# A change to a kernel

A Trainium2 kernel in raw Bass. Each change is traced through the code before it is run; then its result is given, and at the end why.

## The inputs

From the reference program:

~~~python
D_MODEL = 2048
BATCH = 1
SEQ = 256
DEPTH = 1
EPS = 1e-6
SSD_WIDTH = D_MODEL // 2
SSD_HEAD_DIM = 64
SSD_HEADS = SSD_WIDTH // SSD_HEAD_DIM
SSD_GROUPS = 2
SSD_STATE = 128
SSD_CONV = 4
SSD_CHUNK = 128
ATT_WIDTH = D_MODEL - SSD_WIDTH
ATT_HEAD_DIM = 128
ATT_HEADS = ATT_WIDTH // ATT_HEAD_DIM
ATT_KV_HEADS = 4
IDX_HEADS = 16
IDX_HEAD_DIM = 64
IDX_TOPK_MAX = 256
Q_BLOCK = 128
D_FF = 4 * D_MODEL
MIX_WIDTH = SSD_WIDTH + ATT_WIDTH
DT_COL_SCALE = 0.1
N_Z = SSD_WIDTH
N_BC = SSD_GROUPS * SSD_STATE
CONV_CH = SSD_WIDTH + 2 * N_BC
N_DT = SSD_HEADS
N_Q = ATT_HEADS * ATT_HEAD_DIM
N_KV = ATT_KV_HEADS * ATT_HEAD_DIM
N_QI = IDX_HEADS * IDX_HEAD_DIM
N_KI = IDX_HEAD_DIM
N_WI = IDX_HEADS
IN_SIZES = (N_Z, CONV_CH, N_DT, N_Q, N_KV, N_KV, N_QI, N_KI, N_WI)
IN_WIDTH = N_Z + CONV_CH + N_DT + N_Q + 2 * N_KV + N_QI + N_KI + N_WI
N_MIXERS = 4
FOX_HEADS = 16
FOX_HEAD_DIM = D_MODEL // FOX_HEADS
LRU_WIDTH = 2688
LRU_BLOCKS = 16
CONV_WIDTH = 4
LRU_C = 8.0
def setup_inputs(seed=0):
    out = dict(first_inputs(seed))
    for name, value in second_inputs(seed + 1).items():
        if name != "x":
            out[name + "_2"] = value
    return out
def setup_inputs(seed=0):
    import zlib
    import numpy as np
    out = dict(_drawn_inputs(seed))
    spreads = {}
    factors = {'conv_b': 6.945,
     'g_ssd': 12.521,
     'g_q': 8.0,
     'g_k': 8.0,
     'g_kidx': 4.6,
     'g_mlp': 3.274,
     'fox_b_f_2': 24.48,
     'norm_g_2': 8.0}
    for name, (base, spread) in spreads.items():
        noise = np.random.default_rng([zlib.crc32(name.encode()), seed]).standard_normal(out[name].shape)
        drawn = base * np.exp(spread * noise) if base else spread * noise
        out[name] = __import__('jax').numpy.asarray(drawn.astype(out[name].dtype))
    for name, factor in factors.items():
        out[name] = (out[name] * factor).astype(out[name].dtype)
    return out
~~~

## The kernel

This version passes the check below. Parts that the changes do not touch are left out, as marked.

~~~python
from contextlib import ExitStack
import concourse.bass as bass
from concourse import mybir
P = 128
TOK = 256
NT = TOK // P
D = 2048
KT = D // P
EPS = 1e-6
NEG = -1e30
SSD_W, HEADS_S, HD_S, GROUPS, STATE, TAPS = 1024, 16, 64, 2, 128, 4
HPG = HEADS_S // GROUPS
# ... lines 13 to 26 left out
W_SMALL = W_KW + HEADS_S
HEADS_F = 16
# ... lines 29 to 31 left out
DOWN = D // 512
HT = HALF // P
# ... lines 34 to 39 left out
UNITS = (3, 6, 8, 11, 14)
# ... lines 41 to 46 left out
AX = mybir.AxisListType.X
SCALE = HD ** -0.5
PARAMS = TAPS * 12 + 14
def hybrid_then_fox(nc, x, g_mix, w_in, conv_w, conv_b, dt_bias, a_log, d_skip, g_ssd, g_q, g_k,
# ... lines 51 to 53 left out
    with ctx:
        def sem(name):
            return ctx.enter_context(nc.semaphore(name))
        def sb(name, shape, dt=F32):
            return ctx.enter_context(nc.sbuf_tensor(name, shape, dt))
        ident = sb("ident", [P, P])
        junk = sb("junk", [P, 512], BF16)
        ssq = sb("ssq", [P, NT, 4])
        gT = sb("gT", [P, 4 * KT])
        rstd = sb("rstd", [P, 6, NT])
        def lined_up(at):
            return -(-at // LINE) * LINE
        arena = lined_up(nc.sbuf_base)
        def region(start, *layers):
            end = start
            for layer in layers:
                at = start
                for name, shape, dt in layer:
                    T[name] = nc.alloc_sbuf_tensor_at(name, shape, dt, offset=at)
                    size = 2 if dt == BF16 else 4
                    for n in shape[1:]:
                        size *= n
                    at += -(-size // 32) * 32
                end = max(end, at)
            assert end <= nc.sbuf_usable_end
            return end
        T = {}
        def combinations(start, at, n):
            low = region(start, [("CH" + at, [P, n, 4, P], F32R)])
# ... lines 83 to 94 stand in the diff
        at = region(arena, [("SM", [P, NT, W_SMALL], F32), ("VB", [P, 3 * HEADS_S + HD_I], F32),
                            ("PR", [PARAMS + 3 * KT, P], F32), ("PC", [P, PARAMS], F32),
# ... lines 97 to 104 left out
        low = region(at, [("NHm", [P, KT, W_SMALL], F32R)])
        region(low, [("NRm", [P, KT, W_SMALL], F32)], [("NLm", [P, KT, W_SMALL], F32R)])
        at = region(at3, [("RCm", [P, TOK], F32), ("SMT", [W_SMALL, TOK], F32)], [("XDD", [P, SSD_W], F32)],
                    [("ST", [P, GROUPS, 512], F32)])
        at = region(at, [("U", [P, CONV_CH // P, TAPS - 1 + TOK], F32)],
                    [("Q", [P, NT, HEADS_A * HD], F32), ("K", [P, NT, KV_A * HD], F32)],
                    [("Z", [P, NT, SSD_W], F32)])
        at = region(at, [("QI", [P, HEADS_I // 2, TOK], F32), ("R", [P, 2, 512], F32)],
                    [("QT", [P, HEADS_A, TOK], F32), ("KTt", [P, KV_A, TOK], F32)])
        at = region(at, [("KI2", [P, NT, 2 * HD_I], F32), ("KIT", [P, TOK], F32), ("SC", [P, 3 * P], F32),
                         ("WK", [P, TOK], F32), ("GT", [P, TOK], F32), ("EQ", [P, TOK], F32),
                         ("CS", [P, TOK], F32), ("M8", [P, 8], F32)],
                    [("Lm", [P, 4, 3 * P], F32), ("V", [P, NT, KV_A * HD], F32)])
        combinations(arena, "b", 4)
        at = region(arena, [("HB", [P, NT, D], F32)], [("FQ", [P, HEADS_F, TOK], F32)])
        low = region(at, [("hh", [P, HT, TOK], F32R), ("hl", [P, HT, TOK], F32R), ("RB", [P, 2, 512], F32)])
        combinations(low, "g", 1)
        region(at, [("G1", [P, D], F32)])
        at = region(at, [("FK", [P, HEADS_F, TOK], F32)])
        low = region(at, [("NHf", [P, KT, HEADS_F], F32R)])
        region(low, [("NRf", [P, KT, HEADS_F], F32)], [("NLf", [P, KT, HEADS_F], F32R)])
        low = region(at, [("FV", [P, NT, D], F32), ("PTf", [P, HEADS_F, 3 * P], F32)])
# ... lines 127 to 137 left out
        HB, FQ, hh, hl, RB, FK, G1, FV, PTf = (T[n] for n in "HB FQ hh hl RB FK G1 FV PTf".split())
# ... lines 139 to 141 left out
        FST, G = T["FST"], T["G"]
# ... lines 143 to 145 left out
        bank = [ctx.enter_context(nc.psum_tensor(f"bank{i}", [P, 512], F32)) for i in range(8)]
        acc = [[bank[0], bank[1]], [bank[2], bank[3]]]
# ... lines 148 to 151 left out
        chunk_used = sem("chunk_used")
        acc_freed = [[sem(f"acc_freed{p}{b}") for b in range(2)] for p in range(2)]
# ... lines 154 to 174 left out
        mixed_part = sem("mixed_part")
        mixed_sums = sem("mixed_sums")
        mixed_high = sem("mixed_high")
# ... lines 178 to 183 left out
        sum_ready = sem("sum_ready")
        ssq_ready = sem("ssq_ready")
        var_ready = sem("var_ready")
# ... lines 187 to 189 left out
        piece_landed = [sem(f"piece_landed{k}") for k in range(KT)]
# ... lines 191 to 193 left out
        xh_ready = sem("xh_ready")
# ... lines 195 to 201 left out
        tail_summed = sem("tail_summed")
        tail_squared = sem("tail_squared")
# ... lines 204 to 209 stand in the diff
            "oh_ready", "fqk_part", "fqk_ready", "conv_start", "conv_done", "silu_done",
            "dt_a", "dt_b", "adt_ready", "decay_in", "m_ready",
# ... lines 212 to 218 left out
        FOX = [("fq", 0), ("fk", D)]
# ... lines 220 to 223 left out
        B_WIN, O_WIN = 0, 0
# ... lines 225 to 231 left out
        B_FOX, O_FOX = B_M1 + 2 * B_HALF, O_M1 + O_HALF + O_DOWN[1] + DOWN
        def fox_acc(n):
            return O_FOX + (2 * n - (1 if n else 0) if n <= 8 else 7 + n)
        B_FOUT, O_FOUT = B_FOX + len(FOX), fox_acc(len(FOX))
        B_M2, O_M2 = B_FOUT + DOWN, O_FOUT + DOWN
# ... lines 237 to 242 left out
        PHASES = {b: (1, 1) for b in narrow_chunks}
        PHASES.update((b, (3, 0)) for b in wide_chunks)
# ... lines 245 to 250 left out
        def slot(buffer, b, j):
            high, low = PHASES.get((b, j), PHASES.get(b, (0, 0)))
# ... lines 253 to 307 left out
        def after_slot(b, s):
            return 4 * b + s + 1
        def score_heads(g):
# ... lines 311 to 317 stand in the diff
        def wait_full(eng, name):
            b, n = uses[name]
# ... lines 320 to 323 left out
        def wait_free(eng, name):
            b, n = uses[name]
            if n:
                eng.wait_ge(side_free[b], n)
        def full(ins, name):
            ins.then_inc(side_full[uses[name][0]], 1)
# ... lines 330 to 338 left out
        def _(sp):
# ... lines 340 to 392 left out
            def x_part(i, c0, width):
                cols = slice(c0, c0 + width)
# ... lines 395 to 423 left out
            for t in range(NT):
                for q in range(4):
                    cols = slice(512 * q, 512 * q + 512)
# ... lines 427 to 431 left out
        def split(b, j):
            return 4 * b + j - 3
# ... lines 434 to 493 left out
        def _(act):
            order = [0]
            def after(ins):
                order[0] += 1
                ins.then_inc(act_order, 1)
                act.wait_ge(act_order, order[0])
            def hi(b, j):
                act.wait_ge(raw_landed[j], landed(b, j))
                act.activation(slot(wh, b, j), slot(raw, b, j), ACT.Copy).then_inc(hi_ready, 1)
            def std(name_in, n_in, name_out, dst, src):
                act.wait_ge(name_in, n_in)
                act.activation(dst, src, ACT.Sqrt).then_inc(name_out, 1)
            def take_quarter(m, q):
                if m == 1:
                    act.wait_ge(chunk_used, 4 * (B_WOUT + DOWN - 1) + q + 1)
                for n in (2 * q, 2 * q + 1):
                    take_pair(m, n)
            def take_pair(m, n):
                wait_full(act, ("xt", m, n))
                for i in range(2):
                    k = 2 * n + i
                    ins = act.activation(XH[:, k, :], side_bank(("xt", m, n))[:, i * TOK:(i + 1) * TOK], ACT.Copy,
                                         scale=gT[:, m * KT + k:m * KT + k + 1])
                ins.then_inc(xh_ready, 1)
            def root(m, n):
                std(var_ready, n, std_ready, rstd[:, m, :], rstd[:, m, :])
            def late_norm(m, b):
                hi(b, 0)
                if m == 1:
                    take_quarter(m, 2)
                hi(b, 1)
                squares(m - 1, 3)
                hi(b, 2)
                take_quarter(m, 3)
            def square_sums(which, q, src):
                act.wait_ge(ssq_ready, 4 * which + q + 1)
                after(act.activation(junk[:, :], src[0], ACT.Square, accum_out=ssq[:, 0, q:q + 1]))
                act.activation(junk[:, :], src[1], ACT.Square, accum_out=ssq[:, 1, q:q + 1]).then_inc(ssq_ready, 1)
            def squares(which, q):
                if which == 2:
                    act.wait_ge(chunk_used, 4 * (B_FOUT + q) + 4)
                    square_sums(which, q, [acc[(O_FOUT + q) % 2][t][:, :] for t in range(NT)])
                else:
                    act.wait_ge(sum_ready, 4 * (which - which // 3) + q + 1)
                    src = HB if which == 4 else X
                    square_sums(which, q, [src[:, t, 512 * q:512 * q + 512] for t in range(NT)])
# ... lines 540 to 549 left out
            def take(kind, o, n, b):
# ... lines 551 to 569 left out
                act.activation(dst, src[0:dst.shape[0], 0:dst.shape[1]], ACT.Copy, scale=rows_root)\
                   .then_inc(acc_freed[o % 2][1], 1)
            def mlp(b0, o0, u0, which):
                m = 3 if which == 4 else 1
                def pair_slot(b, s):
                    if s in UNITS:
                        i = unit(m, UNITS.index(s))
# ... lines 577 to 583 stand in the diff
                    act.wait_ge(chunk_used, 4 * b + 4)
                    for k in range(2):
                        act.wait_ge(hl_ready, 2 * u + k + 1)
                        act.activation(RB[:, k, :], acc[o % 2][k][:, :], ACT.Relu).then_inc(acc_freed[o % 2][k], 1)
                def part(u, o, b, j):
                    act.wait_ge(chunk_used, 4 * b + j + 1)
                    for k in range(2):
                        act.wait_ge(hl_ready, 2 * u + k + 1)
                        act.activation(RB[:, k, TOK:], acc[o % 2][k][:, TOK:], ACT.Copy).then_inc(part_ready, 1)
# ... lines 593 to 599 left out
                def hidden(j, half, n, b):
                    if j >= 2:
                        if half == 0 and n == 0:
                            return
                        u, e, wide, tile = up_acc(half, n), 1, False, 4 * n
                    else:
# ... lines 606 to 608 left out
                        u, e, wide, tile = up_acc(half, n + 1) - 1, 3, half == 0 and n == 0, 4 * n + 2
                        if wide:
                            tile = 4 * n
# ... lines 612 to 631 stand in the diff
                        od = o0 + O_HALF + O_DOWN[1]
                        for s in range(SLOTS):
# ... lines 634 to 636 left out
                        hi(b + UP + 4, 0)
                        act.wait_ge(chunk_used, after_slot(b + UP, UNITS[-1]))
                        act.activation(RB[:, 0, :], acc[od % 2][0][:, :], ACT.Copy)\
                           .then_inc(acc_freed[od % 2][0], 1)
# ... lines 641 to 662 left out
            def first_squares(q):
                act.wait_ge(x_landed[2 * q], 16)
                act.wait_ge(x_landed[2 * q + 1], 16)
                for t in range(NT):
                    ins = act.activation(junk[:, :], X[:, t, 512 * q:512 * q + 512], ACT.Square,
                                         accum_out=ssq[:, t, q:q + 1])
                    if t < NT - 1 or q < 3:
                        after(ins)
                if q == 3:
                    ins.then_inc(ssq_ready, 1)
            act.dma_start(GR[:, :], g_mix[0].rearrange("(k p) -> k p", p=P)).then_inc(gmix_landed, 16)
            wait_full(act, "gmix")
            free(act.activation(gT[:, 0:KT], side_bank("gmix")[:, 0:KT], ACT.Copy), "gmix")
            wait_emptied(act, "gmix")
            for n in range(8):
                if n == 0:
                    piece(0)
                take_pair(0, n)
# ... lines 681 to 688 stand in the diff
                act.activation(T[:, 2, :], T[:, 1, :], ACT.Exp).then_inc(told, 1)
                act.wait_ge(asked, 2)
                act.activation(T[:, 4, :], T[:, 3, :], ACT.Ln).then_inc(told, 1)
            def narrow_hi(m):
                h, came, l = narrow[m]
                act.wait_ge(narrow_landed, 48 if m else 32)
                act.activation(h[:, :, :], came[:, :, :], ACT.Copy).then_inc(narrow_high, 1)
# ... lines 696 to 727 left out
            def gated_squares(g):
                act.wait_ge(step["y_ready"], g + 1)
                for t in range(NT):
                    act.activation(junk[:, :], Y[:, t, 512 * g:512 * g + 512], ACT.Square,
                                   accum_out=SQS[:, 56 + 2 * t + g:57 + 2 * t + g]).then_inc(step["yss_ready"], 1)
# ... lines 733 to 908 left out
            for n in range(DOWN):
                for j in range(4):
                    if n or j >= 2:
                        hi(B_FOUT + n, j)
# ... lines 913 to 915 left out
                        fox_high(j + 4)
                    if n and j == 1:
# ... lines 918 to 930 stand in the diff
                act.wait_ge(tail_summed, t + 1)
                act.activation(junk[:, :], HB[:, t, 1536:], ACT.Square, accum_out=ssq[:, t, 3:4])\
# ... lines 933 to 935 left out
                act.activation(rstd[:, 5, t:t + 1], rstd[:, 5, t:t + 1], ACT.Sqrt).then_inc(tail_root, 1)
        @block.vector
        def _(dve):
            order = [0]
            def after(ins):
                order[0] += 1
                ins.then_inc(dve_order, 1)
                dve.wait_ge(dve_order, order[0])
            def lo(b, j):
                dve.wait_ge(hi_ready, split(b, j))
                dve.tensor_tensor(slot(wl, b, j), slot(raw, b, j), slot(wh, b, j).bitcast(F32), ALU.subtract)\
                   .then_inc(lo_ready, 1)
            def low_xt(name, n, sem_n):
                dve.wait_ge(xh_ready, sem_n)
                bk = side_bank(name)[:, :]
                dst = slice(2 * n, 2 * n + 2)
                ins = dve.tensor_tensor(XL[:, dst, :], bk.rearrange("p (k t) -> p k t", k=2),
                                        XH[:, dst, :].bitcast(F32), ALU.subtract)
                free(ins, name)
            def mean_square(m, n_ssq):
                dve.wait_ge(ssq_ready, n_ssq)
                after(dve.tensor_reduce(rstd[:, m, :], ssq[:, :, :], AX, ALU.add))
                return dve.tensor_scalar(rstd[:, m, :], rstd[:, m, :], 1.0 / D, EPS, ALU.mult, ALU.add)
            def inverse_square(m, n_ssq):
                after(mean_square(m, n_ssq))
                after(dve.reciprocal(rstd[:, m, :], rstd[:, m, :]))
            def inverse_root(m, n):
                dve.wait_ge(std_ready, n)
                dve.reciprocal(rstd[:, m, :], rstd[:, m, :]).then_inc(step["rs_ready"], 1)
                dve.wait_ge(step["rs_ready"], n)
            def low_pair(m, n):
                dve.wait_ge(xh_ready, (0, 12, 20, 36)[m] + n + 1)
                dve.wait_ge(gains_ready, 1)
                for i in range(2):
                    k = 2 * n + i
                    ins = dve.scalar_tensor_tensor(out=XL[:, k, :],
# ... lines 972 to 977 stand in the diff
                    low_pair(m, n)
            def late_norm(m, b, o):
                lo(b, 0)
                if m == 1:
                    low_quarter(m, 2)
                add_panel(o, b - 1, 3, X, rstd[:, 1, :] if m == 2 else None)
# ... lines 984 to 1004 left out
            def add_panel(o, b, q, dst, scale=None, first=False):
                dve.wait_ge(chunk_used, 4 * b + 4)
                cols = slice(512 * q, 512 * q + 512)
                for t in range(NT):
# ... lines 1009 to 1011 left out
                    elif scale is not None:
                        ins = dve.scalar_tensor_tensor(out=dst[:, t, cols], in0=src, scalar=scale[:, t:t + 1],
                                                       in1=dst[:, t, cols], op0=ALU.mult, op1=ALU.add)
                    else:
                        ins = dve.tensor_tensor(dst[:, t, cols], src, dst[:, t, cols], ALU.add)
# ... lines 1017 to 1047 left out
            def attn_logits(a, h, L, M, st):
# ... lines 1049 to 1054 left out
                bk, s0 = side_bank(("S", a, h)), 4 * (h % 4)
# ... lines 1056 to 1070 left out
            def attn_low(h):
                dve.wait_ge(step["oh_ready"], h + 1)
                ins = dve.tensor_tensor(XL[:, 8 + h, :], side_bank(("O", 0, h))[:, 0:TOK],
                                        XH[:, 8 + h, :].bitcast(F32), ALU.subtract)
                free(ins, ("O", 0, h))
            def mlp(b0, o0, u0, dst, m):
# ... lines 1077 to 1093 left out
                def low(u, tile, wide):
# ... lines 1095 to 1100 left out
                def hidden(j, half, n):
                    if j >= 2:
                        if half == 0 and n == 0:
                            return
                        u, wide, tile = up_acc(half, n), False, 4 * n
                    else:
# ... lines 1107 to 1109 left out
                        u, wide = up_acc(half, n + 1) - 1, half == 0 and n == 0
# ... lines 1111 to 1123 left out
                def combos_sums(i, u):
# ... lines 1125 to 1135 left out
                    dve.tensor_tensor(cs[:, 3, :], a12, cs[:, 1, :], ALU.subtract).then_inc(comb_sums, 1)
                def combos_low(i):
                    cs, ch, cl = combos(m, i)
                    dve.wait_ge(comb_high, unit(m, i) + 1)
                    dve.tensor_tensor(cl, cs, ch.bitcast(F32), ALU.subtract).then_inc(comb_low, 1)
                def pair_slot(b, s):
                    j = s % 4
                    if s not in UNITS:
                        lo(b + s // 4, j)
                        return
                    i = UNITS.index(s)
# ... lines 1147 to 1163 stand in the diff
                    return dve.scalar_tensor_tensor(out=d, in0=src, scalar=scale[:, t:t + 1], in1=d,
                                                    op0=ALU.mult, op1=ALU.add)
                def products(b, o):
                    r0, r1 = RB[:, 0, :], RB[:, 1, :]
                    q6, q7, p5 = acc[o % 2][1], acc[(o + 1) % 2][0], acc[(o + 1) % 2][1]
                    c = 6 * (m // 3)
                    dve.wait_ge(chunk_used, after_slot(b, UNITS[-1]))
                    dve.wait_ge(acc_freed[o % 2][0], o // 2 + 1)
                    dve.tensor_tensor(r1, q6[:, :], r0, ALU.subtract).then_inc(acc_freed[o % 2][1], 1)
                    add(0, 0, r0).then_inc(pair_part, 1)
                    dve.wait_ge(acc_freed[o % 2][1], o // 2 + 1)
                    dve.wait_ge(pair_part, c + 1)
                    dve.tensor_tensor(r0, r1, p5[:, :], ALU.subtract).then_inc(pair_part, 1)
# ... lines 1177 to 1184 left out
                def direct(b):
                    c = 6 * (m // 3)
                    dve.wait_ge(chunk_used, 4 * (b + 4))
                    dve.wait_ge(pair_part, c + 4)
                    dve.tensor_tensor(RB[:, 0, :], side[2][:, :], RB[:, 1, :], ALU.subtract).then_inc(pair_part, 1)
# ... lines 1190 to 1195 left out
                    for q in range(2):
                        dve.engine_nop().then_inc(sum_ready, 1)
                for half in range(2):
# ... lines 1199 to 1205 stand in the diff
                        for s in range(SLOTS):
                            pair_slot(b + UP, s)
                            if s < 2:
                                hidden(s, half, UP)
                            if s == (UNITS[0] + 1):
                                combos_low(NU - 1)
                        lo(b + UP + 4, 0)
# ... lines 1213 to 1276 left out
            def step_sizes():
                T = DTS
# ... lines 1279 to 1290 left out
            def score_add(g):
                t, per, hs = score_heads(g)
                wait_emptied(dve, ("score", g))
                for i in range(per):
# ... lines 1295 to 1298 left out
                    else:
                        ins = dve.scalar_tensor_tensor(out=SC[:, ctr(t)], in0=src, scalar=w, in1=SC[:, ctr(t)],
# ... lines 1301 to 1345 left out
            def conv_rest(i):
                dve.wait_ge(step["conv_start"], i + 1)
                for j in range(1, TAPS):
                    ins = dve.scalar_tensor_tensor(out=XC[:, i, :], in0=U[:, i, j:j + TOK],
# ... lines 1350 to 1407 left out
            def gated(g):
                cols = slice(512 * g, 512 * g + 512)
# ... lines 1410 to 1414 left out
            def gated_norm(g):
                for t in range(NT):
                    cols = slice(512 * g, 512 * g + 512)
# ... lines 1418 to 1485 left out
            def fox_logs():
                narrow_rows(2)
                dve.wait_ge(fb_landed, 16)
                T = FS
# ... lines 1490 to 1543 left out
            for n in range(8):
                for i in range(2):
                    k = 2 * n + i
                    dve.wait_ge(xh_ready, n + 1)
                    ins = dve.scalar_tensor_tensor(out=XL[:, k, :],
                                                   in0=side_bank(("xt", 0, n))[:, i * TOK:(i + 1) * TOK],
                                                   scalar=gT[:, k:k + 1], in1=XH[:, k, :].bitcast(F32),
                                                   op0=ALU.mult, op1=ALU.subtract)
                    if i == 0:
                        ins.then_inc(opening_low, 1)
                    else:
# ... lines 1555 to 1560 stand in the diff
                for j in range(4):
                    ahead(lo, B_WIN, 4 * n + j + 1)
                    if prev and j == (1 if prev[0] == "z" else 0):
                        take(*prev)
                    mix_side(4 * n + j)
                prev = (kind, O_WIN + n, seen.get(kind, 0), B_WIN + n)
# ... lines 1567 to 1599 left out
            for n, (kind, col) in enumerate(FOX):
                for j in range(4):
                    ahead(lo, B_FOX, 4 * n + j + 1)
# ... lines 1603 to 1605 left out
                    if j == 0 and prev and not 2 <= n <= 8:
                        take(*prev)
                prev = (kind, fox_acc(n), seen.get(kind, 0), B_FOX + n)
# ... lines 1609 to 1629 stand in the diff
                cols = slice(512 * q, 512 * q + 512)
                for t in range(NT):
                    ins = dve.tensor_tensor(HB[:, t, cols], HB[:, t, cols], G[:, cols], ALU.mult)
# ... lines 1633 to 1635 left out
            lo(B_FOUT, 1)
            for n in range(2, 6):
                fox_low(n)
            for n in range(DOWN):
                for j in range(4):
                    if n or j >= 2:
                        lo(B_FOUT + n, j)
                    if n == 0 and j >= 2:
                        fox_low(j + 4)
# ... lines 1645 to 1663 stand in the diff
            tail = slice(1536, 2048)
            for t in range(NT):
                if t == 0:
                    dve.wait_ge(first_tokens, 1)
                else:
                    dve.wait_ge(chunk_used, 4 * B_END)
                dve.scalar_tensor_tensor(out=HB[:, t, tail], in0=acc[o % 2][t][:, :], scalar=rstd[:, 3, t:t + 1],
                                         in1=HB[:, t, tail], op0=ALU.mult, op1=ALU.add).then_inc(tail_summed, 1)
                mine = rstd[:, 5, t:t + 1]
                dve.wait_ge(ssq_ready, 20)
                dve.wait_ge(tail_squared, t + 1)
                after(dve.tensor_reduce(mine, ssq[:, t, :], AX, ALU.add))
                dve.tensor_scalar(mine, mine, 1.0 / D, EPS, ALU.mult, ALU.add).then_inc(tail_mean, 1)
# ... lines 1677 to 1684 left out
                for q in range(4):
                    cols = slice(512 * q, 512 * q + 512)
# ... lines 1687 to 1689 left out
        def _(pe):
            def acc_wait(o, n=None):
                n = o // 2 if n is None else n
                if not (isinstance(n, int) and n == 0):
                    for t in range(2):
                        pe.wait_ge(acc_freed[o % 2][t], n)
            def rows(b, j, o_par, first, last, k0, h=XH, l=XL, tokens=range(NT), used=chunk_used):
                pe.wait_ge(lo_ready, split(b, j))
                for kk in range(4):
                    for t in tokens:
                        o = acc[o_par][t][:, :]
                        sh, sl = (z[:, k0 + kk, t * P:(t + 1) * P] for z in (h, l))
                        mh, ml = (slot(z, b, j)[:, kk, :] for z in (wh, wl))
                        pe.matmul(o, sh, mh, start=first and kk == 0, stop=False)
                        pe.matmul(o, sh, ml, start=False, stop=False)
                        mm = pe.matmul(o, sl, mh, start=False, stop=last and kk == 3)
                if used is not None:
                    mm.then_inc(used, 1)
            def cols(b, j, o_par, first, last, k0):
# ... lines 1709 to 1712 left out
            def half_cols(b, o):
                for j in range(4):
# ... lines 1715 to 1718 left out
                    for kk in range(8):
                        k = 8 * e + kk
                        at = 256 * (kk % 2)
                        for f in range(2):
                            bk = acc[x % 2][f]
# ... lines 1724 to 1739 left out
            def warm(n, bk=acc[1][1]):
                for i in range(n):
                    pe.transpose(bk[:, 0:P], ident[:, :], ident[:, :])
            def turn_first(n):
                pe.wait_ge(x_landed[n], 16)
                turn_pair(0, n)
            def opening_panel():
# ... lines 1747 to 1750 left out
                warm(6)
                for k in range(KT):
                    if k % 2:
                        wait_emptied(pe, ("xt", 0, k // 2))
                    else:
                        pe.wait_ge(opening_low, k // 2 + 1)
                    pe.wait_ge(piece_low, k + 1)
# ... lines 1758 to 1765 stand in the diff
                    turn_pair(m, n)
            def turn_pair(m, n):
                wait_free(pe, ("xt", m, n))
                bk = side_bank(("xt", m, n))
                for i in range(4):
                    k, t = 2 * n + i // 2, i % 2
                    mm = pe.transpose(bk[:, i * P:(i + 1) * P], X[:, t, k * P:(k + 1) * P], ident[:, :])
                full(mm, ("xt", m, n))
            def first_panel(form, m, b, o, plan={}):
                for j in range(4):
                    if j == 0:
                        acc_wait(o)
                    wait_emptied(pe, ("xt", m, 2 * j))
                    wait_emptied(pe, ("xt", m, 2 * j + 1))
                    form(b, j, o % 2, j == 0, j == 3, 4 * j)
                    if j == 1:
# ... lines 1782 to 1792 stand in the diff
                    mm = k_tile(b, k // 4, k % 4, o % 2, k == 0, k == KT - 1, k)
                    if k % 4 == 3:
                        mm.then_inc(chunk_used, 1)
                    if k % 4 == 1 and k < 12:
                        turn_quarter(m, k // 4 + 1)
            def panel(form, b, o, plan={}, slot=0):
                acc_wait(o)
# ... lines 1800 to 1809 left out
            def eight(b, s):
                j = s % 4
                pe.wait_ge(lo_ready, split(b + s // 4, j))
                for k in range(2):
                    for t in range(NT):
                        a = [z[:, 2 * s + k, t * P:(t + 1) * P] for z in (hh, hl)]
                        for c in range(2):
                            mm = three(side[2 * t + c], a, [slot(z, b + s // 4, j)[:, 2 * k + c, :] for z in (wh, wl)],
                                       s == 0 and k == 0, s == SLOTS - 1 and k == 1)
                mm.then_inc(chunk_used, 1)
            def seven(m, b, s, o):
                j, i = s % 4, UNITS.index(s)
# ... lines 1822 to 1828 stand in the diff
                p1, q6, q7, p5 = acc[o % 2][0], acc[o % 2][1], acc[(o + 1) % 2][0], acc[(o + 1) % 2][1]
                pe.wait_ge(lo_ready, split(b + s // 4, j))
# ... lines 1831 to 1838 left out
                three(side[2], a22, t4).then_inc(chunk_used, 1)
# ... lines 1840 to 1876 left out
            def attn_scores(a, h):
                bk = side_bank(("S", a, h))
# ... lines 1879 to 1883 left out
            def attn_turn(a, h, L):
                pe.wait_ge(step["probs_ready"], a * HEADS_A + h + 1)
                bk = side_bank(("PT", a, h))
# ... lines 1887 to 1889 left out
            def attn_values(a, h, PT):
# ... lines 1891 to 1895 left out
                bk = side_bank(("O", a, h))
# ... lines 1897 to 1914 left out
            def fill(name):
                wait_free(pe, name)
                bk = side_bank(name)
# ... lines 1918 to 2053 left out
            for n, (kind, col) in enumerate(FOX):
# ... lines 2055 to 2057 left out
                elif n:
                    panel(rows, B_FOX + n, fox_acc(n), FOX_AT, 4 * n)
            acc_wait(O_FOUT)
            for j in range(4):
                pe.wait_ge(step["fl_ready"], 2 * j + 2)
# ... lines 2063 to 2070 stand in the diff
        'fox_w_out_2']
def kernel(**inputs):
    import numpy as np
# ... lines 2074 to 2085 left out
~~~

## The check

Each version is built for the chip and then run in the instruction-level simulator with its race detector on. The run must end, and the outputs must be finite and agree with the reference within bounds. A version can fail by a data race, a semaphore race, a deadlock, NaN or inf, wrong values, a read of memory that it has not written, or a refusal by the build. The simulator fills memory that was never written with NaN and refuses most reads of bytes that still belong to an earlier tile.

## Change 1, to the kernel above

~~~diff
--- before.py
+++ after.py
@@ -83,12 +83,15 @@
             return region(low, [("CS" + at, [P, n, 4, P], F32)], [("CL" + at, [P, n, 4, P], F32R)])
         combinations(arena, "x", 4)
         arena = region(arena, [("X", [P, NT, D], F32)])
-        low = region(arena, [("TH", [P, 3, 512], F32R)])
-        region(region(low, [("TS", [P, 3, 512], F32)], [("TL", [P, 3, 512], F32R)]), [("G", [P, D], F32)])
+        def mixtures(start, at):
+            low = region(start, [("TH" + at, [P, 3, 512], F32R)])
+            return region(low, [("TS" + at, [P, 3, 512], F32)], [("TL" + at, [P, 3, 512], F32R)])
+        mixtures(region(mixtures(arena, "0"), [("G", [P, D], F32)]), "1")
         arena = region(arena, [("XHL", [P, KT, 2, TOK], F32R)])
         slots = [P, 3 * SLOT + 4 * 512 + (TURNS - 1) * ASIDE]
         arena = lined_up(region(arena, [("wh", slots, F32R)]))
-        X, XHL, TH, TS, TL, wh = (T[n] for n in "X XHL TH TS TL wh".split())
+        X, XHL, wh = T["X"], T["XHL"], T["wh"]
+        TH, TS, TL = ([T[n + at] for at in "01"] for n in ("TH", "TS", "TL"))
         XH, XL = XHL[:, :, 0, :], XHL[:, :, 1, :]
         arena = lined_up(region(arena, [("raw", slots, F32)], [("wl", slots, F32R)]))
         raw, wl = T["raw"], T["wl"]
@@ -204,6 +207,13 @@
         tail_mean = sem("tail_mean")
         tail_root = sem("tail_root")
         tail_inverse = sem("tail_inverse")
+        norm_tokens = sem("norm_tokens")
+        norm_squared = sem("norm_squared")
+        norm_mean = sem("norm_mean")
+        norm_root = sem("norm_root")
+        norm_inverse = sem("norm_inverse")
+        norm_summed = sem("norm_summed")
+        norm_low = sem("norm_low")
         step = {n: sem(n) for n in (
             "ki_var", "ki_std", "ki_rows", "scores_used",
             "qk_var", "qk_std", "qk_normed", "logits_ready", "exp_ready", "probs_ready",
@@ -311,7 +321,7 @@
             t, per, n = (0, 4, g) if g < 4 else (1, 2, g - 4)
             return t, per, [n % 2 + 2 * (per * (n // 2) + i) for i in range(per)]
         def ahead(part, b, n):
-            if n > (3 if b == 0 else 2):
+            if n > (4 if b == 0 else 2):
                 part(b + n // 4, n % 4)
         def side_bank(name):
             return side[uses[name][0]]
@@ -577,7 +587,8 @@
                         act.wait_ge(mixed_right, i + 1)
                         hi(b + s // 4, s % 4)
                         act.wait_ge(mixed_sums, i + 1)
-                        act.activation(TH[:, :, :], TS[:, :, :], ACT.Copy).then_inc(mixed_high, 1)
+                        at = UNITS.index(s) % 2
+                        act.activation(TH[at][:, :, :], TS[at][:, :, :], ACT.Copy).then_inc(mixed_high, 1)
                     else:
                         hi(b + s // 4, s % 4)
                 def whole(u, o, b):
@@ -612,20 +623,20 @@
                     o, u = o0 + half * O_HALF + u, u0 + half * U_HALF[0] + u
                     if j % 2:
                         high(u, tile, wide)
-                    elif wide:
-                        whole(u, o, b)
-                    else:
-                        part(u, o, b, e)
                         if half and tile // 2 - 1 in UNITS:
                             i = UNITS.index(tile // 2 - 1)
                             cs, ch, cl = combos(m, i)
                             act.wait_ge(comb_sums, unit(m, i) + 1)
                             act.activation(ch, cs, ACT.Copy).then_inc(comb_high, 1)
+                    elif wide:
+                        whole(u, o, b)
+                    else:
+                        part(u, o, b, e)
                 for half in range(2):
                     b = b0 + half * B_HALF
                     for n in range(UP):
                         for j in range(4):
-                            if n or j >= (2 if half else 3):
+                            if n or j >= (2 if half else 3 if which == 1 else 4):
                                 hi(b + n, j)
                             hidden(j, half, n, b + n)
                     if half:
@@ -681,8 +692,10 @@
                 if n:
                     piece(2 * n)
                 piece(2 * n + 1)
-                if n > 1 and n % 2 == 0:
+                if n in (2, 4):
                     first_squares(n // 2 - 1)
+            hi(B_WIN + 1, 0)
+            first_squares(2)
             first_squares(3)
             def dt_logs(T, asked, told):
                 act.wait_ge(asked, 1)
@@ -918,13 +931,21 @@
                         squares(2, n - 1)
             hi(B_M2, 0)
             act.activation(rstd[:, 5, :], rstd[:, 2, :], ACT.Sqrt)
-            squares(2, 3)
-            root(4, 3)
+            for t in range(NT):
+                if t == 0:
+                    act.wait_ge(norm_tokens, 1)
+                else:
+                    act.wait_ge(chunk_used, 4 * (B_FOUT + DOWN))
+                act.activation(junk[:, :], acc[(O_FOUT + 3) % 2][t][:, :], ACT.Square, accum_out=ssq[:, t, 3:4])\
+                   .then_inc(ssq_ready if t else norm_squared, 1)
+                act.wait_ge(norm_mean, t + 1)
+                act.activation(rstd[:, 4, t:t + 1], rstd[:, 4, t:t + 1], ACT.Sqrt).then_inc(norm_root, 1)
             take_quarter(3, 0)
             hi(B_M2, 1)
+            hi(B_M2, 2)
             take_quarter(3, 1)
+            hi(B_M2, 3)
             take_quarter(3, 2)
-            hi(B_M2, 2)
             take_quarter(3, 3)
             mlp(B_M2, O_M2, U_HALF[1], 4)
             for t in range(NT):
@@ -972,6 +993,8 @@
                                                    in0=side_bank(("xt", m, n))[:, i * TOK:(i + 1) * TOK],
                                                    scalar=gT[:, m * KT + k:m * KT + k + 1],
                                                    in1=XH[:, k, :].bitcast(F32), op0=ALU.mult, op1=ALU.subtract)
+                    if m == 3 and k == 0:
+                        ins.then_inc(norm_low, 1)
                 free(ins, ("xt", m, n))
             def low_quarter(m, q):
                 for n in (2 * q, 2 * q + 1):
@@ -1147,17 +1170,18 @@
                     n = unit(m, i)
                     w = [slot(raw, b + s // 4, j)[:, q, :] for q in range(4)]
                     dve.wait_ge(raw_landed[j], landed(b + s // 4, j))
-                    dve.wait_ge(chunk_used, after_slot(b, UNITS[i - 1]) if i else 4 * b)
-                    dve.tensor_tensor(TS[:, 0, :], w[0], w[1], ALU.add).then_inc(mixed_part, 1)
+                    th, ts, tl = (z[i % 2] for z in (TH, TS, TL))
+                    dve.wait_ge(chunk_used, after_slot(b, UNITS[i - 2]) if i > 1 else 4 * b)
+                    dve.tensor_tensor(ts[:, 0, :], w[0], w[1], ALU.add).then_inc(mixed_part, 1)
                     dve.tensor_tensor(w[1], w[1], w[3], ALU.add).then_inc(mixed_right, 1)
                     dve.wait_ge(mixed_part, 2 * n + 1)
-                    dve.tensor_tensor(TS[:, 1, :], TS[:, 0, :], w[3], ALU.add).then_inc(mixed_part, 1)
+                    dve.tensor_tensor(ts[:, 1, :], ts[:, 0, :], w[3], ALU.add).then_inc(mixed_part, 1)
                     dve.wait_ge(mixed_part, 2 * n + 2)
-                    dve.tensor_tensor(TS[:, 2, :], TS[:, 1, :], w[2], ALU.add).then_inc(mixed_sums, 1)
+                    dve.tensor_tensor(ts[:, 2, :], ts[:, 1, :], w[2], ALU.add).then_inc(mixed_sums, 1)
                     dve.wait_ge(mixed_sums, n + 1)
                     lo(b + s // 4, j)
                     dve.wait_ge(mixed_high, n + 1)
-                    dve.tensor_tensor(TL[:, :, :], TS[:, :, :], TH[:, :, :].bitcast(F32), ALU.subtract)\
+                    dve.tensor_tensor(tl[:, :, :], ts[:, :, :], th[:, :, :].bitcast(F32), ALU.subtract)\
                        .then_inc(mixed_low, 1)
                 def add(t, c, src):
                     d = dst[:, t, 512 * c:512 * c + 512]
@@ -1199,7 +1223,7 @@
                     b, od = b0 + half * B_HALF, o0 + half * O_HALF + O_DOWN[half]
                     for n in range(UP):
                         for j in range(4):
-                            if n or j >= (2 if half else 3):
+                            if n or j >= (2 if half else 3 if m == 1 else 4):
                                 lo(b + n, j)
                             hidden(j, half, n)
                     if half:
@@ -1555,6 +1579,7 @@
                         free(ins, ("xt", 0, n))
                     if k:
                         piece(k)
+            lo(B_WIN + 1, 0)
             seen = {}
             prev = None
             for n, (kind, col) in enumerate(WIN):
@@ -1609,21 +1634,30 @@
                 seen[kind] = seen.get(kind, 0) + 1
             def fox_panel(q, tokens=range(NT)):
                 cols, o = slice(512 * q, 512 * q + 512), O_FOUT + q
-                dve.wait_ge(ssq_ready, 10 + q)
+                if q == 3 and 0 in tokens:
+                    dve.wait_ge(norm_squared, 1)
+                else:
+                    dve.wait_ge(ssq_ready, 10 + q)
                 if q == 0:
                     dve.wait_ge(g1_landed, 16)
                 for t in tokens:
                     dve.tensor_tensor(HB[:, t, cols], acc[o % 2][t][:, :], G1[:, cols], ALU.mult)\
                        .then_inc(acc_freed[o % 2][t], 1)
-            def fox_added(q):
+            def fox_added(q, t):
                 cols, o = slice(512 * q, 512 * q + 512), O_FOUT + q
-                for t in range(NT):
-                    dve.wait_ge(acc_freed[o % 2][t], o // 2 + 1)
-                for t in range(NT):
-                    ins = dve.scalar_tensor_tensor(out=X[:, t, cols], in0=HB[:, t, cols],
-                                                   scalar=rstd[:, 4, t:t + 1], in1=X[:, t, cols],
-                                                   op0=ALU.mult, op1=ALU.add)
-                ins.then_inc(sum_ready, 1)
+                dve.wait_ge(acc_freed[o % 2][t], o // 2 + 1)
+                dve.scalar_tensor_tensor(out=X[:, t, cols], in0=HB[:, t, cols], scalar=rstd[:, 4, t:t + 1],
+                                         in1=X[:, t, cols], op0=ALU.mult, op1=ALU.add)\
+                   .then_inc(sum_ready if t else norm_summed, 1)
+            def norm_factor(t):
+                mine = rstd[:, 4, t:t + 1]
+                dve.wait_ge(ssq_ready, 13 if t else 12)
+                dve.wait_ge(norm_squared, 1)
+                after(dve.tensor_reduce(mine, ssq[:, t, :], AX, ALU.add))
+                dve.tensor_scalar(mine, mine, 1.0 / D, EPS, ALU.mult, ALU.add).then_inc(norm_mean, 1)
+                dve.wait_ge(norm_root, t + 1)
+                dve.reciprocal(mine, mine).then_inc(norm_inverse, 1)
+                dve.wait_ge(norm_inverse, t + 1)
             def last_gain(q):
                 dve.wait_ge(ssq_ready, 18 + q)
                 dve.wait_ge(g_landed, 16)
@@ -1645,19 +1679,23 @@
                     if n and j == 1:
                         fox_panel(n - 1)
             lo(B_M2, 0)
-            mean_square(4, 13).then_inc(var_ready, 1)
-            inverse_root(4, 3)
-            fox_added(0)
+            norm_factor(0)
+            for q in range(3):
+                fox_added(q, 0)
             fox_panel(3, [0])
+            fox_added(3, 0)
+            norm_factor(1)
+            fox_added(0, 1)
+            fox_panel(3, [1])
             low_quarter(3, 0)
-            fox_added(1)
-            fox_panel(3, [1])
+            fox_added(1, 1)
             lo(B_M2, 1)
             low_quarter(3, 1)
-            fox_added(2)
-            fox_added(3)
+            fox_added(2, 1)
+            lo(B_M2, 2)
+            fox_added(3, 1)
             low_quarter(3, 2)
-            lo(B_M2, 2)
+            lo(B_M2, 3)
             low_quarter(3, 3)
             mlp(B_M2, O_M2, U_HALF[1], HB, 3)
             o = O_M2 + O_HALF + O_DOWN[1] + DOWN - 1
@@ -1758,8 +1796,10 @@
                     mm = k_tile(B_WIN, k // 4, k % 4, O_WIN % 2, k == 0, k == KT - 1, k)
                     if k % 4 == 3:
                         mm.then_inc(chunk_used, 1)
-                    if k == 0 or k % 2 and k < KT - 3:
+                    if k == 0 or k % 2 and k < KT - 5:
                         turn_first(k // 2 + (2 if k else 1))
+                    if k == KT - 7:
+                        turn_first(7)
             def turn_quarter(m, q):
                 pe.wait_ge(sum_ready, 4 * (m - 1) + q + 1)
                 for n in (2 * q, 2 * q + 1):
@@ -1782,11 +1822,26 @@
                         turn_quarter(m, 3)
                     side_work(plan, j)
             def normed_panel(m, b, o):
-                acc_wait(o)
-                warm(30, acc[o % 2][1])
-                turn_quarter(m, 0)
+                for t in range(NT):
+                    if t:
+                        acc_wait(o)
+                        warm(14, acc[o % 2][1])
+                        pe.wait_ge(sum_ready, 4 * (m - 1) + 1)
+                    else:
+                        pe.wait_ge(norm_summed, 1)
+                    for n in range(2):
+                        if t == 0:
+                            wait_free(pe, ("xt", m, n))
+                        bk = side_bank(("xt", m, n))
+                        for i in range(2):
+                            mm = pe.transpose(bk[:, (2 * i + t) * P:(2 * i + t + 1) * P],
+                                              X[:, t, (2 * n + i) * P:(2 * n + i + 1) * P], ident[:, :])
+                        if t:
+                            full(mm, ("xt", m, n))
                 for k in range(KT):
-                    if k % 2 == 0:
+                    if k == 0:
+                        pe.wait_ge(norm_low, 1)
+                    elif k == 1 or k % 2 == 0:
                         wait_emptied(pe, ("xt", m, k // 2))
                     if k % 4 == 0:
                         pe.wait_ge(lo_ready, split(b, k // 4))
@@ -1822,7 +1877,7 @@
                 cs, ch, cl = combos(m, i)
                 n, first, last = unit(m, i), i == 0, i == NU - 1
                 w11, w_right, w21, w22 = ([slot(z, b + s // 4, j)[:, q, :] for z in (wh, wl)] for q in range(4))
-                t1, t2, t4 = ([z[:, q, :] for z in (TH, TL)] for q in range(3))
+                t1, t2, t4 = ([z[i % 2][:, q, :] for z in (TH, TL)] for q in range(3))
                 s1, s2, s3, s4 = ([z[:, q, :] for z in (ch, cl)] for q in range(4))
                 a11, a12 = ([z[:, 2 * s + k, 0:P] for z in (hh, hl)] for k in range(2))
                 a22 = [z[:, 2 * s + 1, P:2 * P] for z in (hh, hl)]
@@ -2063,8 +2118,16 @@
                 rows(B_FOUT, j, O_FOUT % 2, j == 0, j == 3, 4 * j)
                 if j < 2:
                     side_work(FOX_AT, 48 + j)
-            for n in range(1, DOWN):
+            for n in range(1, DOWN - 1):
                 panel(rows, B_FOUT + n, O_FOUT + n)
+            n = DOWN - 1
+            acc_wait(O_FOUT + n)
+            for j in range(2):
+                rows(B_FOUT + n, j, (O_FOUT + n) % 2, j == 0, False, 4 * j)
+            for t in range(NT):
+                for j in (2, 3):
+                    rows(B_FOUT + n, j, (O_FOUT + n) % 2, False, j == 3, 4 * j, tokens=[t],
+                         used=chunk_used if t else norm_tokens if j == 3 else None)
             mlp(3, B_M2, O_M2, U_HALF[1])
 _INS = ['x', 'g_mix', 'w_in', 'conv_w', 'conv_b', 'dt_bias', 'a_log', 'd_skip', 'g_ssd', 'g_q', 'g_k', 'g_kidx',
         'w_out', 'g_mlp', 'w_up', 'w_down', 'norm_g_2', 'mlp_w1_2', 'mlp_w2_2', 'fox_w_in_2', 'fox_b_f_2',
~~~

### Trace

1. Hunks in order.
 - Layout: TH, TS, TL become two sets, "0" before G and "1" after it, all under XHL.
 - Seven semaphores, `norm_*`.
 - `ahead`: threshold 4 for b == 0.
 - ACT unit copy: indexed by `UNITS.index(s) % 2`.
 - ACT `hidden`: the combination copy moves to odd j; the mlp `hi` bound is 4 when `which` is not 1.
 - ACT opening: `hi(B_WIN + 1, 0)` before squares 2 and 3.
 - ACT fox tail: per-token square and root; `hi(B_M2, 3)` moved up.
 - DVE `low_pair`: `norm_low`.
 - DVE `pair_slot`: two sets, wait on unit i-2.
 - DVE mlp bound; opening `lo`; `fox_panel`, `fox_added`, `norm_factor` and their order.
 - PE opening turns, `normed_panel`, `seven`, and the last B_FOUT panel split by token.

2. Space. `region` starts every layer at `start`, so TS and TL share bytes, as before. One set is 6144 + 6144 = 12288 B. Set 0 is 0..12288, G 12288..20480, set 1 20480..32768. XHL is 16·2·256·4 = 32768 B. The overlay ends exactly at XHL's end, so `wh` is not touched and G keeps its place.

3. Are set 1's bytes still XHL when first written? Unit i = 1 waits `4 * b`, with b the pair chunk after the up panels. PE has then finished every XH/XL read of the up phase. ACT writes TH1 only after `mixed_sums`, behind that wait. The next XH write into k ≥ 10 needs PE transposes issued after the pair slots. Closed.

4. Reuse. UNITS = (3, 6, 8, 11, 14). Unit 2 (slot 8) rewrites set 0 and waits `after_slot(b, 3)`, whose increment is on the last `three(side[2], a22, t4)` of unit 0. Unit 3 waits slot 6, unit 4 slot 8. ACT uses `UNITS.index(s) % 2`, DVE `i % 2`, and PE `z[i % 2]` with i = UNITS.index(s); the indices agree. The `mixed_part` waits 2n+1 and 2n+2 still count two increments per unit, all from DVE. Closed.

5. Opening. Old `ahead` did chunk (1,0) at count 4; now 4 is skipped and 5 gives (1,1). ACT and DVE each do (1,0) once, before anything else counted by `split(1,0) = 1`. Can `hi(B_WIN+1, 0)` block for ever? PE's opening needs pieces and pairs that ACT and DVE have finished before their moved lines, so `chunk_used` can pass 4 without it. The SP queue order is left out. `first_squares(2)` and `(3)` still run in order, and the one `ssq_ready` increment is still at q == 3.

6. Opening turns: k=0→1, 1→2, 3→3, 5→4, 7→5, 9→6, then 7 at k == 9. Every pair comes once. At k=9 PE has already waited for pair 4 to be emptied, and ACT and DVE empty later pairs without PE's matmuls, so `wait_free` for pair 7 cannot close a cycle.

7. Last fox panel. j=0,1 run both tokens, two `chunk_used`. For t=0, j=2 gives none and j=3 gives `norm_tokens`; for t=1, j=2,3 give `chunk_used`. The total is four, and each count follows both tokens' reads of that slot. `first` is true only at j=0, so nothing restarts. ACT reads token 0's bank while PE writes token 1's bank, a different bank. The Trainium skill (PSUM) says matmuls complete in program order, so `norm_tokens` covers the whole group.

8. Norm handshake. ACT at t=0 waits `norm_tokens`, squares, and increments `norm_squared`. DVE `norm_factor(0)` waits `ssq_ready` 12 and `norm_squared` 1, reduces, and increments `norm_mean`. ACT roots; DVE waits `norm_root` 1, inverts, and waits its own `norm_inverse`. At t=1 ACT waits `chunk_used` 4·(B_FOUT+DOWN), squares, and `ssq_ready` becomes 13. Are columns 0..2 of ssq complete? `squares(2, 0..2)` bring `ssq_ready` from 9 to 12. Later `squares(3, 0)` overwrites ssq only after `sum_ready` 9, which `fox_added(0, 1)` gives after `norm_factor(1)` reduced. Closed.

9. Does the lost `act.wait_ge(ssq_ready, 12)` leave junk written twice unordered? Both writers are ACT, and a chain of waits orders them: DVE's `fox_panel(2)` waits `ssq_ready` 12 before its later `lo` of the last fox panel, PE waits `lo_ready` before the matmul that raises `norm_tokens`, and ACT waits `norm_tokens` before the t=0 square. The new t=0 and t=1 squares are themselves separated by `norm_mean`. This is not a fault on the printed lines.

10. Removed `root(4, 3)` and `inverse_root(4, 3)` took counts 3 of `var_ready`, `std_ready`, `rs_ready`. The tail uses its own semaphores, and the printed mlp factor is `inverse_square`, which uses none of these. A user of count 4 could only be in left-out lines.

11. PSUM reads by DVE. `fox_panel(3, [0])` waits `norm_squared`, so ACT has left that bank; `fox_panel(3, [1])` waits `ssq_ready` 13. `acc_freed` gains one per bank. `fox_added(q, t)` waits `acc_freed` for its own t, so HB is written before it is read, including q=3.

12. `normed_panel`. t=0 waits `norm_summed` 1, which is `fox_added(0, 0)`, so X[:, 0, 0:512] is ready. Columns `(2*i+t)*P` from X tile 2n+i match `turn_pair`'s `i*P` with k = 2n+i//2, t = i%2. t=1 waits `sum_ready` 9, transposes, and sets `full`. `warm` writes acc[o % 2][1] after `acc_wait`, and DVE is then reading only the other parity. Whether pairs 0 and 1 sit in different side banks is set in left-out lines.

13. k=0 waits `norm_low`, on XL[:, 0]; DVE had waited `xh_ready` for the pair. k=1 waits pair 0 emptied, k=2 pair 1, then each even k. XH overwrites what fox output read, but ACT passed `chunk_used` 4·(B_FOUT+DOWN) before `take_quarter(3, 0)`.

14. Cycle test. ACT: take 0, hi 1, hi 2, take 1, hi 3, take 2, take 3. DVE: low 0, add 1, lo 1, low 1, add 2, lo 2, add 3, low 2, lo 3, low 3. PE turns quarters 1, 2, 3 after k=1, 5, 9, needing `sum_ready` 10, 11, 12, each added before the low that PE has not yet reached. B_M2's `hi` and `lo` order stays 0..3, and mlp then starts at n=1 through bound 4. The first mlp keeps 3 if its `which` is 1, as `squares(1, ...)` on X suggests; its call is left out.

15. Moved combination copy. ACT now does it after `high` at odd j with the same tile and u. The last one lands at s=1, before DVE's `combos_low(NU - 1)` at s == 4. Would DVE wait `comb_high` at an even j that `high` depends on? The other `combos_low` calls are left out; the printed one lags by slots, which gives no sign of a cycle.

16. No printed line leads to a failure. The riskiest access is set 1 over XHL, closed by `after_slot(b, UNITS[i - 2]) if i > 1 else 4 * b`; next is the token-wise norm, closed by `norm_mean`, `norm_root` and `norm_inverse`. The remaining doubt is a deadlock through the left-out combination or SP lines. The forecast is a pass.

Verdict before the run: it passes the check (chance of passing: 82 in 100).

### Result

The version passed the check. It also gave the right result on a Trainium2 chip.

## Why change 1 passed

A near version failed with a data race:

~~~text
PsumBankConflict: PSUM bank conflict (core 0): DVE READ(bank4) and the earlier Activation READ(bank4) both use PSUM bank 4, partitions 0-31, and nothing orders them: the earlier instruction is Activation instruction #708 and engine DVE is only synchronized with Activation instructions through #707.
Prior Instruction I-2588 : ACT Activation out=[dt.float32r@XHL_60_set+512:[[8192, 128], [1, 256]]] in=[dt.float32@bank4_set+256:[[512, 128], [1, 256]], 0, dt.float32@gT_set+49:[[64, 128], [1, 1]], 0] func=ActivationFunctionType.Copy  update:S[xh_ready]++1
[cut]
~~~

From that version to this one:

~~~diff
--- before.py
+++ after.py
@@ -214,5 +214,4 @@
         norm_inverse = sem("norm_inverse")
         norm_summed = sem("norm_summed")
-        norm_high = sem("norm_high")
         norm_low = sem("norm_low")
         step = {n: sem(n) for n in (
@@ -526,6 +525,4 @@
                     ins = act.activation(XH[:, k, :], side_bank(("xt", m, n))[:, i * TOK:(i + 1) * TOK], ACT.Copy,
                                          scale=gT[:, m * KT + k:m * KT + k + 1])
-                    if m == 3 and k == 0:
-                        ins.then_inc(norm_high, 1)
                 ins.then_inc(xh_ready, 1)
             def root(m, n):
@@ -989,11 +986,8 @@
                 dve.wait_ge(step["rs_ready"], n)
             def low_pair(m, n):
+                dve.wait_ge(xh_ready, (0, 12, 20, 36)[m] + n + 1)
                 dve.wait_ge(gains_ready, 1)
                 for i in range(2):
                     k = 2 * n + i
-                    if m == 3 and k == 0:
-                        dve.wait_ge(norm_high, 1)
-                    else:
-                        dve.wait_ge(xh_ready, (0, 12, 20, 36)[m] + n + 1)
                     ins = dve.scalar_tensor_tensor(out=XL[:, k, :],
                                                    in0=side_bank(("xt", m, n))[:, i * TOK:(i + 1) * TOK],
~~~

The weakest place is the first pair of the normed panel. `side_bank(("xt", m, n))` is one bank holding both k tiles: ACT reads columns 0 to 255 for the first tile, then 256 to 511 for the second.

`dve.wait_ge(xh_ready, (0, 12, 20, 36)[m] + n + 1)` keeps DVE out. The `xh_ready` increment stands after ACT's loop, on its second activation, so DVE reads the bank only when ACT has finished with it. This version speeds up only the later edge, from DVE to PE: `norm_low` releases PE after the first low tile, and PE's matmuls write another bank.

The near version also released DVE early. `norm_high` rose on ACT's k == 0 copy, and DVE's k == 0 low tile waited on that instead of on `xh_ready`. The message fits: I-2588 is the k = 1 copy (`XHL_60_set+512`, `bank4_set+256`, `gT_set+49`, where 49 = 3·16 + 1), while DVE is synchronized only through #707, likely the k = 0 copy. The columns differ, yet the bank is shared.

The rule comes from the message and from the Trainium skill's PSUM page: two engines on one bank and quadrant collide, read against read and disjoint columns included. The near version on a chip: not run.

The trace in hindsight. The forecast was right. Step 13 touched the deciding line with "DVE had waited `xh_ready` for the pair", but gave it only as cover for PE's reads at k=0 and did not ask whether ACT and DVE could read that side bank together; step 11 asked this only of the `acc` banks. Step 16 ranked set 1 over XHL and the norm handshake as riskiest instead.

The arithmetic of steps 2, 4, 6, 8 and 14 recounts correctly. Step 10's "the printed mlp factor is `inverse_square`" rested on left-out lines: only the definition is printed, not the call. Steps 5, 12, 14 and 15 left doubts on the SP order, the side banks, the first mlp's `which` and the other `combos_low` calls; the pass settles these for the simulator, and the chip run gave the right result.

To carry over. When a handshake is split to release a consumer after half of a PSUM bank, check whether the producer's engine still reads the other half: ScalarE and VectorE reads of one bank and quadrant need an order even at disjoint columns.
